# A change to a kernel

A Trainium2 kernel in raw Bass. Each change is traced through the code before it is run; then its result is given, and at the end why.

## The inputs

From the reference program:

~~~python
D_MODEL = 1024
BATCH = 1
SEQ = 1024
DEPTH = 1
CTX_LEN = 256
GRID_W = 64
D_MIX = D_MODEL
GLA_WIDTH = D_MIX // 2
CONV_WIDTH = D_MIX // 4
POOL_WIDTH = D_MIX - GLA_WIDTH - CONV_WIDTH
GLA_HEADS = 4
GLA_DV = GLA_WIDTH // GLA_HEADS
GLA_DK = GLA_DV // 2
GLA_KEY_WIDTH = GLA_HEADS * GLA_DK
GATE_RANK = 16
GATE_TAU = 16.0
CHUNK = 64
CONV_K = 3
CONV_HEADS = 4
POOL_WINDOWS = (2, 4, 8, 16)
POOL_GROUP = POOL_WIDTH // len(POOL_WINDOWS)
D_FF = 4 * D_MODEL
N_MOD = 6
EPS = 1e-6
Q_OFF = 0
K_OFF = Q_OFF + GLA_KEY_WIDTH
V_OFF = K_OFF + GLA_KEY_WIDTH
G_OFF = V_OFF + GLA_WIDTH
R_OFF = G_OFF + 2 * GATE_RANK
CB_OFF = R_OFF + GLA_WIDTH
CC_OFF = CB_OFF + CONV_WIDTH
CH_OFF = CC_OFF + CONV_WIDTH
P_OFF = CH_OFF + CONV_WIDTH
IN_COLS = P_OFF + POOL_WIDTH
kernel_name = 'hybrid_gla_conv_pool_dit_trunk'
_drawn_inputs = setup_inputs
def setup_inputs(seed: int = 0) -> dict:
    key = jax.random.key(seed)
    ks = jax.random.split(key, 20)
    f32 = jnp.float32
    nrm = lambda k, shape, s: jax.random.normal(k, shape, f32) * s
    return {
        'x': nrm(ks[0], (BATCH, SEQ, D_MODEL), 1.0),
        'c': nrm(ks[1], (BATCH, D_MODEL), 1.0),
        'ctx': nrm(ks[2], (BATCH, CTX_LEN, D_MODEL), 1.0),
        'c_ctx': nrm(ks[3], (D_MODEL,), 1.0),
        'w_mod': nrm(ks[4], (DEPTH, D_MODEL, N_MOD * D_MODEL), 0.5 * D_MODEL ** -0.5),
        'b_mod': nrm(ks[5], (DEPTH, N_MOD * D_MODEL), 0.02),
        'norm1_w': 1.0 + nrm(ks[6], (DEPTH, D_MODEL), 0.02),
        'norm2_w': 1.0 + nrm(ks[7], (DEPTH, D_MODEL), 0.02),
        'w_in': nrm(ks[8], (DEPTH, D_MODEL, IN_COLS), D_MODEL ** -0.5),
        'gla_gate_w': nrm(ks[9], (DEPTH, 2, GATE_RANK, GLA_KEY_WIDTH), GATE_RANK ** -0.5),
        'gla_gate_b': jax.random.uniform(ks[10], (DEPTH, 2, GLA_KEY_WIDTH), f32, 1.0, 5.0),
        'gla_norm_w': 1.0 + nrm(ks[11], (DEPTH, GLA_DV), 0.02),
        'conv_w': nrm(ks[12], (DEPTH, CONV_K, CONV_WIDTH), CONV_K ** -0.5),
        'pool_w': nrm(ks[13], (DEPTH, len(POOL_WINDOWS), POOL_GROUP, POOL_GROUP), POOL_GROUP ** -0.5),
        'pool_scale': 1.0 + nrm(ks[14], (DEPTH, POOL_WIDTH), 0.02),
        'w_out': nrm(ks[15], (DEPTH, D_MIX, D_MODEL), D_MIX ** -0.5),
        'w_mlp1': nrm(ks[16], (DEPTH, D_MODEL, D_FF), D_MODEL ** -0.5),
        'w_mlp2': nrm(ks[17], (DEPTH, D_FF, D_MODEL), D_FF ** -0.5),
        'final_norm_w': 1.0 + nrm(ks[18], (D_MODEL,), 0.02),
    }
def setup_inputs(seed=0):
    import zlib
    import numpy as np
    out = dict(_drawn_inputs(seed))
    spreads = {}
    factors = {'norm1_w': 6.302,
     'norm2_w': 41.263,
     'gla_gate_w': 2.749,
     'gla_norm_w': 64.0,
     'pool_scale': 64.0,
     'final_norm_w': 8.427,
     'ctx': 5.58,
     'c_ctx': 8.0,
     'gla_gate_b': 3.481}
    for name, (base, spread) in spreads.items():
        noise = np.random.default_rng([zlib.crc32(name.encode()), seed]).standard_normal(out[name].shape)
        drawn = base * np.exp(spread * noise) if base else spread * noise
        out[name] = __import__('jax').numpy.asarray(drawn.astype(out[name].dtype))
    for name, factor in factors.items():
        out[name] = (out[name] * factor).astype(out[name].dtype)
    return out
~~~

## The kernel

This version passes the check below. Parts that the changes do not touch are left out, as marked.

~~~python
from contextlib import ExitStack
import concourse.bass as bass
from concourse import mybir
F32 = mybir.dt.float32
F32R = mybir.dt.float32r
U8 = mybir.dt.uint8
U32 = mybir.dt.uint32
ALU = mybir.AluOpType
ACT = mybir.ActivationFunctionType
P = 128
D = 1024
KT = D // P
# ... lines 13 to 29 left out
KIB = 1024
PROJ = ["V0", "V1", "V2", "V3", "K0", "K1", "Q0", "Q1", "P0", "P1", "CC0", "CH0", "CB0",
        "R0", "R1", "CC1", "CH1", "R2", "R3", "CB1"]
NPROJ = len(PROJ)
# ... lines 34 to 37 left out
T_OUT = NPROJ
T_MLP = T_OUT + KT
# ... lines 40 to 88 left out
for _t in range(NPROJ):
# ... lines 90 to 101 left out
def hybrid_trunk(nc, wstream, wg_in, wm1, wm2, xt, ct, small_in, gw_in, out):
    ctx = ExitStack()
    with ctx:
# ... lines 105 to 112 left out
        raw = at("raw", [P, 2, KT, P], F32, area(8 * KIB))
        w_hi = at("w_hi", [P, 2, KT, P], F32R, area(8 * KIB))
        w_lo = at("w_lo", [P, 2, KT, P], F32R, area(8 * KIB))
# ... lines 116 to 212 left out
        raw_loaded = [sem("raw_loaded0"), sem("raw_loaded1")]
# ... lines 214 to 219 left out
        hi_made = sem("hi_made")
        split_done = sem("split_done")
        tile_done = sem("tile_done")
# ... lines 223 to 291 left out
        def stream_free(t):
            return M_OF[PROJ[t]] + 1 if t < NPROJ else M_OUT + t - NPROJ + 1
# ... lines 294 to 304 left out
            return (yconv[:, k - 4, :] if k < 6 else ypool[:, k - 6, :]), (lambda ap: ap)
        def mix_parts(k):
            n = MIX_ORDER.index(k)
            return (early_hi[:, n, :], early_lo[:, n, :]) if n < 2 else (a_hi[:, k, :], a_lo[:, k, :])
        block = ctx.enter_context(nc.Block())
        @block.sync
        def _(sp):
            sp.dma_start(small[:, 0:NFIRST], small_in[:, 0:NFIRST]).then_inc(small_in_done, 16)
            def load_wmod(j):
                sp.dma_start(wmod[:, j, :, :].rearrange("p k c -> p (k c)"), wm1[j]).then_inc(wmod_loaded[j], 16)
            def load_tile(t):
                if t >= 2:
                    sp.wait_ge(split_done, t - 1)
                sp.dma_start(raw[:, t % 2, :, :].rearrange("p k c -> p (k c)"), wstream[t]).then_inc(raw_loaded[t % 2], 16)
            def load_mod(n):
                if n >= 2:
                    sp.wait_ge(mod_taken, n - 1)
                sp.dma_start(mbuf[:, n % 2, :], wm2[n // KT, n % KT]).then_inc(mbuf_loaded[n % 2], 16)
            load_wmod(0)
            sp.dma_start(xs[:, :, N:NA], ct).then_inc(ctx_loaded, 16)
            for k in range(KT):
                sp.dma_start(xs[:, k, 0:N], xt[k]).then_inc(x_loaded[k], 16)
                if k == 2:
                    load_wmod(1)
            load_wmod(2)
            sp.dma_start(wg[:, :, :].rearrange("p k c -> p (k c)"), wg_in).then_inc(wg_loaded, 16)
            load_tile(0)
            load_wmod(3)
            sp.dma_start(gw[:, :, :].rearrange("r h c -> r (h c)"), gw_in).then_inc(gw_loaded, 16)
            sp.dma_start(small[:, NFIRST:NSMALL], small_in[:, NFIRST:NSMALL]).then_inc(masks_loaded, 16)
            for t in range(1, 4):
                load_tile(t)
            sp.wait_ge(h1_lo, KT)
            slot = {n: KT * (j + 1) + 1 for j, part in enumerate(IN_GATES) for n in part}
            slot.update({n: q for q, n in MOD_SLOT.items()})
            loads = [(slot[max(n - 2, 0)], 0, load_mod, n) for n in range(4 * KT)]
            loads += [(KT * (t - 3) + 3, 1, load_tile, t) for t in range(4, T_OUT + 2)]
            for _, _, load, n in sorted(loads, key=lambda x: (x[0], x[1], x[3])):
                load(n)
            sp.wait_ge(o_done, 2 * HEADS)
            sp.dma_start(X[:, 0:4, :], xt[0:4].rearrange("k p n -> p k n")).then_inc(x2_loaded[0], 16)
            load_tile(T_OUT + 2)
            sp.wait_ge(lo_made, KT)
            sp.dma_start(X[:, 4:8, :], xt[4:8].rearrange("k p n -> p k n")).then_inc(x2_loaded[1], 16)
            load_tile(T_OUT + 3)
            with sp.Fori(T_OUT // 2 + 2, NSTREAM // 2) as i:
                for b in range(2):
                    sp.wait_ge(split_done, i * 2 + (b - 1))
                    sp.dma_start(raw[:, b, :, :].rearrange("p k c -> p (k c)"),
                                 wstream[bass.ds(i * 2 + b, 1)].rearrange("a p c -> p (a c)")).then_inc(raw_loaded[b], 16)
            for half in range(2):
                cols = slice(half * HALF, (half + 1) * HALF)
                for k in OUT_ORDER:
                    if k < OUT_DVE:
                        sp.wait_ge(out_made, half * OUT_DVE + k + 1)
                    else:
                        sp.wait_ge(out_made_act, half * (KT - OUT_DVE) + k - OUT_DVE + 1)
                    sp.dma_start(out[k][:, cols], X[:, k, cols]).then_inc(out_stored, 16)
            sp.wait_ge(out_stored, 16 * 2 * KT)
        @block.gpsimd
        def _(pool):
            link = chain(pool, pool_chain)
            pool.wait_ge(small_in_done, 16)
            link(pool.memset(gmask[:, :], 1))
            pool.memset(gmask[:, 0:N + 1:CH], 0).then_inc(masks_made, 1)
            pool.wait_ge(wg_loaded, 16)
            hi, lo = wg_parts[:, :, 0:2 * RANK], wg_parts[:, :, 2 * RANK:4 * RANK]
            link(pool.tensor_scalar(hi, wg[:, :, :], 1.0, None, ALU.mult))
            pool.tensor_tensor(lo, wg[:, :, :], hi.bitcast(F32), ALU.subtract).then_inc(wg_split, 1)
            def split(b, n, linked):
                pool.tensor_tensor(w_hi[:, b, :, :], raw[:, b, :, :], ones.unsqueeze(1).broadcast_to([P, KT, P]),
                                   ALU.mult).then_inc(linked, 1)
                pool.wait_ge(linked, n)
# ... lines 378 to 387 stand in the diff
                    pool.memset(a_f[:, :, :], 0.0)
                    pool.memset(a_b[:, :, :], 0.0)
                    pool.memset(upad[:, :, :], 0.0).then_inc(pads_made, 1)
                if t >= 2 and PROJ[t - 2] in ("P0", "P1"):
                    i = int(PROJ[t - 2][1])
                    pool.wait_ge(summed, i + 1)
                    pool.wait_ge(masks_loaded, 16)
                    y = ypool[:, i, :].rearrange("p (s t) -> p s t", t=SEG)
                    a = COLS["inv"][0] + i * SEG
                    link(pool.tensor_tensor(y, y, small[:, a:a + SEG].unsqueeze(1).broadcast_to([P, NSEG, SEG]), ALU.mult))
                    pool.tensor_tensor(y, y, upad[:, :, 9:9 + SEG], ALU.subtract).then_inc(pooled, 1)
                    if i == 1:
                        pool.wait_ge(pooled, 2)
                        pool.memset(zpad[:, :, :], 0.0).then_inc(pads_made, 1)
                if t == 0:
                    pool.wait_ge(rs1_made, 1)
                    for k in range(NORM1_DVE, KT):
                        pool.tensor_tensor(xs[:, k, :], xs[:, k, :], rs1[:, :], ALU.mult).then_inc(x_scaled_pool, 1)
                    pool.wait_ge(wg_split, 1)
                    link(pool.memset(pmask[:, :, :], 1))
                    pool.memset(pmask[:, :, 0], 0).then_inc(masks_made, 1)
            for t in (T_OUT, T_OUT + 1):
                pool.wait_ge(raw_loaded[t % 2], 16 * (t // 2 + 1))
                pool.wait_ge(tile_done, stream_free(t - 2))
                split(t % 2, t + 1, hi_made)
            def split_pairs(first, last):
                with pool.Fori(first, last) as i:
                    for b in range(2):
                        pool.wait_ge(raw_loaded[b], i * 16 + 16)
                        pool.wait_ge(tile_done, i * 2 + (b - 2 + M_OUT - T_OUT + 1))
                        split(b, i * 2 + (b + 1), hi_made)
            split_pairs(T_OUT // 2 + 1, T_MLP // 2)
            def scale_blocks(half):
                cols = slice(half * HALF, (half + 1) * HALF)
                pool.wait_ge(rs2_made, half + 1)
                for k in H2_POOL[half]:
                    pool.wait_ge(xg_made, xg_count(k, half))
                    pool.tensor_tensor(xg[:, k, cols], xg[:, k, cols], rs2[:, cols], ALU.mult).then_inc(h2_scaled_pool, 1)
            scale_blocks(0)
            for b in range(2):
                pool.wait_ge(raw_loaded[b], 16 * (T_MLP // 2 + 1))
                pool.wait_ge(tile_done, stream_free(T_MLP + b - 2))
                split(b, T_MLP + b + 1, hi_made)
            scale_blocks(1)
            split_pairs(T_MLP // 2 + 1, NSTREAM // 2)
            for half in range(2):
                cols = slice(half * HALF, (half + 1) * HALF)
                pool.wait_ge(rs3_made, half + 1)
                for k in range(OUT_DVE, KT):
                    pool.tensor_tensor(X[:, k, cols], X[:, k, cols], rs2[:, cols], ALU.mult).then_inc(out_scaled, 1)
        @block.tensor
        def _(pe):
            def of_a(k):
                return a_hi[:, k, :], a_lo[:, k, :]
            def of_h(k):
                return h_hi[:, k, :], h_lo[:, k, :]
            def product(bank, slot, parts, order=range(KT), ready=None, after=None):
                for n, k in enumerate(order):
                    if ready is not None:
                        ready(n, k)
                    first, last = n == 0, n == KT - 1
                    h, l = parts(k)
                    for w, x, begin, end in ((w_hi, h, first, False), (w_hi, l, False, False), (w_lo, h, False, last)):
                        for half in range(2):
                            ins = pe.matmul(main[:, bank, half * HALF:(half + 1) * HALF], w[:, slot, k, :],
                                            x[:, half * HALF:(half + 1) * HALF], start=begin, stop=end)
                    if after is not None and not last:
                        after(k)
                ins.then_inc(tile_done, 1)
            def half_product(bank, slot, parts, half, order=range(KT), ready=None, within=None):
                for n, k in enumerate(order):
                    if ready is not None:
                        ready(half, n)
                    if within is not None and n == 3:
                        within()
                    h, l = parts(k)
                    for w, x, begin, end in ((w_hi, h, n == 0, False), (w_hi, l, False, False),
                                             (w_lo, h, False, n == KT - 1)):
                        ins = pe.matmul(main[:, bank, half * HALF:(half + 1) * HALF], w[:, slot, k, :],
                                        x[:, half * HALF:(half + 1) * HALF], start=begin, stop=end)
                return ins
            def squares_summed(acc_made, nth, s_out, half):
                pe.wait_ge(acc_made, KT + half)
                cols = slice(half * HALF, (half + 1) * HALF)
                pe.matmul(sm[:, half, :], ones, acc2[:, cols], start=True, stop=False)
                pe.wait_ge(sq_last, 2 * nth + half + 1)
                pe.matmul(sm[:, half, :], ones, sq2[:, cols], start=False, stop=True).then_inc(s_out, 1)
            def context_product(m, w_h, w_l, rows):
                for k in range(KT):
                    for w, x, begin, end in ((w_h, c_hi, k == 0, False), (w_h, c_lo, False, False),
                                             (w_l, c_hi, False, k == KT - 1)):
                        ins = pe.matmul(ob[0:rows, (m % 2) * HALF:(m % 2) * HALF + NC], w(k), x[:, k, :],
                                        start=begin, stop=end)
                return ins
            def modulation_rows(j):
                s = S_OF[("rows", j)]
                if s >= 2:
# ... lines 485 to 601 left out
            def gate_products(j):
# ... lines 603 to 614 left out
                ins.then_inc(tile_done, 1)
            def first_products(k):
# ... lines 617 to 627 left out
                if end:
                    ins.then_inc(tile_done, 1)
                for w, x, c, b, e in ((w_hi, a_hi, c_hi, begin, False), (w_hi, a_lo, c_lo, False, False),
                                      (w_lo, a_hi, c_hi, False, end)):
                    ins = both(1, slice(0, P), w[:, 0, k, :], x, c, b, e)
                if end:
                    ins.then_inc(tile_done, 1)
            modulation_rows(2)
            pe.wait_ge(wg_split, 1)
            pe.wait_ge(split_done, 1)
# ... lines 638 to 646 left out
            for t, name in enumerate(PROJ[1:], 1):
                m = M_OF[name]
                pe.wait_ge(split_done, t + 1)
                if m <= M_OF["K1"]:
                    pe.wait_ge(*ctx_freed(m - 2))
                    context_product(m, lambda k: w_hi[:, t % 2, k, :], lambda k: w_lo[:, t % 2, k, :], P)
# ... lines 653 to 661 left out
            def out_pair(m_free, t_ready, first):
                for b in range(2):
                    pe.wait_ge(split_done, t_ready + b)
# ... lines 665 to 668 left out
            out_pair((M_OUT - 2) // 2 + 1, T_OUT + 1, True)
            with pe.Fori(1, KT // 2 - 1) as i:
                out_pair(i + ((M_OUT - 2) // 2 + 1), i * 2 + (T_OUT + 1), False)
            def last_pair(m_free, t_ready, acc_made, nth, s_out, parts, order=range(KT)):
                for b in range(2):
                    pe.wait_ge(split_done, t_ready + b)
                    pe.wait_ge(main_free[1 - b], m_free + b)
                    half_product(1 - b, b, parts, 0, order).then_inc(half_done, 1)
                half_product(1, 0, parts, 1, order,
                             within=lambda: squares_summed(acc_made, nth, s_out, 0)).then_inc(tile_done, 1)
                half_product(0, 1, parts, 1, order).then_inc(tile_done, 1)
            last_pair(KT // 2 - 1 + (M_OUT - 2) // 2 + 1, T_OUT + KT - 1, acc2_made, 0, sums2_done, mix_parts, MIX_ORDER)
            def mlp_pair(parts, m_free, t_ready, ready=None):
                for b in range(2):
                    pe.wait_ge(split_done, t_ready + b)
# ... lines 684 to 688 left out
            for b in range(2):
                pe.wait_ge(split_done, ready0 + b)
# ... lines 691 to 693 left out
            for b in range(2):
                half_product(1 - b, b, of_h, 1, H_ORDER, normed).then_inc(tile_done, 1)
# ... lines 696 to 715 left out
        def _(act):
# ... lines 717 to 730 left out
            def copy_rows(j):
# ... lines 732 to 735 left out
                act.activation(mrow[:, j % 2, :], sm[0:2, s % 2, :], ACT.Copy).then_inc(small_free[s % 2], 1)
# ... lines 737 to 747 left out
            for k in range(KT):
                act.wait_ge(h1_made, k + 1)
                act.activation(a_hi[:, k, :], xs[:, k, 0:N], ACT.Copy)
                act.activation(c_hi[:, k, :], xs[:, k, N:NA], ACT.Copy).then_inc(h1_hi, 1)
                if k in (0, 2):
                    copy_rows(2 + k // 2)
                if k == 4:
                    act.wait_ge(gw_loaded, 16)
                    act.activation(gw_parts[0:64, :, :], gw[0:64, :, :], ACT.Copy)
                    act.activation(gw_parts[96:128, :, :], gw[96:128, :, :], ACT.Copy)
                    act.activation(gw_hi[64:96, :, :], gw[64:96, :, :], ACT.Copy).then_inc(gw_rounded, 1)
            def v_to_tokens(h, i):
                s = S_OF[("vt", h, i)]
                act.wait_ge(small_done, s + 1)
                if i < 2:
                    act.activation(vtok[:, 4 * i:4 * i + 4, h * DV:(h + 1) * DV],
                                   sm[:, s % 2, :].rearrange("p (t e) -> p t e", t=4), ACT.Copy).then_inc(small_free[s % 2], 1)
                else:
                    act.activation(vct0[:, h * DV:(h + 1) * DV], sm[:, s % 2, 0:DV], ACT.Copy)
                    act.activation(vct1[:, h * DV:(h + 1) * DV], sm[:, s % 2, DV:2 * DV], ACT.Copy).then_inc(small_free[s % 2], 1)
            def k_to_tokens(h, i):
                s = S_OF[("kt", h, i)]
                act.wait_ge(small_done, s + 1)
                act.activation(ktok[:, h % 2, 4 * i:4 * i + 4, :], sm[:, s % 2, :].rearrange("p (t e) -> p t e", t=4),
                               ACT.Copy).then_inc(small_free[s % 2], 1)
            def kc_to_tokens(p):
                s = S_OF[("kc", p)]
                act.wait_ge(small_done, s + 1)
                act.activation(kctok[:, 2 * p:2 * p + 2, :, :], sm[:, s % 2, :].rearrange("p (h q e) -> p h q e", h=2, q=2),
                               ACT.Copy).then_inc(small_free[s % 2], 1)
            def updates(h, n):
                s = S_OF[("u", h, n)]
                if n == 0:
# ... lines 781 to 783 left out
                    act.activation(tst[0:DK, h % 2, 0, :], state[0:DK, h, :], ACT.Copy)
                    act.activation(tst[DK:P, h % 2, NCH - 1, :], state[DK:P, h, :], ACT.Copy)
# ... lines 786 to 789 left out
                act.activation(tst[0:DK, h % 2, c[a] + 1:c[b - 1] + 2:2, :], src[0:DK, a:b], ACT.Copy)
                a, b = (1, 4) if c[0] == 0 else (0, 4)
                act.activation(tst[DK:P, h % 2, c[a] - 1:c[b - 1]:2, :], src[DK:P, a:b], ACT.Copy).then_inc(small_free[s % 2], 1)
            def decay_states(h, i):
                act.wait_ge(states_made, 2 * (NCH - 1) * (h + 1))
                for n in range(8 * i, 8 * i + 8):
                    ins = act.activation(tst[:, h % 2, n, :], tst[:, h % 2, n, :], ACT.Copy, scale=decay[:, h, n:n + 1])
                ins.then_inc(states_decayed, 1)
            def outputs(h, i):
                if i == 1:
                    act.wait_ge(o_done, 2 * (h + 1))
                    act.wait_ge(summed, 2)
                    if h >= 1:
                        act.wait_ge(y_normed, h)
                    act.activation(sqo[:, :], ob[:, :], ACT.Square).then_inc(sqo_made, 1)
            def head_sums(h, i):
                s = S_OF[("ns", h, i)]
                act.wait_ge(small_done, s + 1)
                half = slice(i * HALF, (i + 1) * HALF)
                rsqrt(rso[:, half], sm[:, s % 2, :], DV, rso_made, small_freed(s))
            def pool_product(i, half):
                s = S_OF[("pl", i, half)]
                act.wait_ge(small_done, s + 1)
                act.activation(ypool[:, i, half * HALF:(half + 1) * HALF], sm[:, s % 2, :], ACT.Copy,
                               scale=one_col("ps", i)).then_inc(small_free[s % 2], 1)
            jobs = {"vt": v_to_tokens, "kt": k_to_tokens, "kc": kc_to_tokens, "u": updates, "mx": decay_states, "O": outputs,
                    "ns": head_sums, "pl": pool_product}
            def after_g():
                act.wait_ge(tile_done, 1)
                act.wait_ge(h1_made, KT)
                act.activation(zsb[0:32, 0:N], main[0:32, 0, :], ACT.Copy)
                act.activation(zsb[0:32, N:NA], ob[0:32, 0:NC], ACT.Copy).then_inc(z_copied, 1)
            def after_v(h, m):
                if h >= 1:
                    act.wait_ge(small_done, S_OF[("vt", h - 1, 2)] + 1)
                act.activation(vtmp[:, N:NA], ob[:, (m % 2) * HALF:(m % 2) * HALF + NC], ACT.Copy).then_inc(ctx_free[m % 2], 1)
                if h == 0:
                    act.wait_ge(z_copied, 1)
                    act.activation(zsb[64:96, :], zsb[0:32, :].bitcast(F32), ACT.Copy).then_inc(z_copied, 1)
                act.activation(vtmp[:, 0:N], main[:, m % 2, :], ACT.Copy).then_inc(main_free[m % 2], 1)
            def gates(j):
                m = M_OF[f"g{j}"]
                act.wait_ge(gate_min, j + 1)
                act.activation(t2[:, 0:N], main[:, m % 2, :], ACT.Abs, bias=one_col("gb", j)).then_inc(main_free[m % 2], 1)
                act.activation(t2[:, N:NA], ob[:, (m % 2) * HALF:(m % 2) * HALF + NC], ACT.Abs,
                               bias=one_col("gb", j)).then_inc(ctx_free[m % 2], 1)
                act.wait_ge(*main_freed(m))
                act.wait_ge(*ctx_freed(m))
                link(act.activation(t2[:, :], t2[:, :], ACT.Exp, scale=-1.0))
                act.activation(t2[:, :], t2[:, :], ACT.Ln, bias=col("one")).then_inc(gate_log, 1)
            def decays(j):
                act.wait_ge(gate_dif, j + 1)
                act.activation(decay[:, j, :], t2[:, CH - 1:N:CH], ACT.Exp, scale=1.0 / TAU)
                link(act.activation(qe[:, j, :], ku[:, j, :], ACT.Exp, scale=-1.0 / TAU))
                act.activation(ku[:, j, :], ku[:, j, :], ACT.Exp, scale=1.0 / TAU)
                act.activation(kuc[:, j, :], kuc[:, j, :], ACT.Exp, scale=1.0 / TAU).then_inc(gate_exp, 1)
            def after_p(i, m):
                act.wait_ge(pads_made, 1)
                if i == 1:
                    act.wait_ge(pooled, 1)
                act.activation(upad[:, :, 9:9 + SEG], main[:, m % 2, :].rearrange("p (s t) -> p s t", t=SEG),
                               ACT.Copy).then_inc(main_free[m % 2], 1)
            def after_cc(i, m):
                act.wait_ge(pads_made, 2)
                if i == 1:
                    act.wait_ge(*main_freed(M_OF["CB0"]))
                act.activation(zpad[:, :, 1:1 + SEG], main[:, m % 2, :].rearrange("p (s t) -> p s t", t=SEG),
                               ACT.Copy).then_inc(main_free[m % 2], 1)
            def after_r(h, m):
                act.wait_ge(pads_made, 2)
                if h >= 1:
                    act.wait_ge(y_gated, h)
                link(act.activation(rsig[:, :], main[:, m % 2, :], ACT.Abs))
                link(act.activation(rsig[:, :], rsig[:, :], ACT.Exp, scale=-1.0))
                act.activation(rsig[:, :], rsig[:, :], ACT.Ln, bias=col("one")).then_inc(r_log, 1)
# ... lines 865 to 873 stand in the diff
                            jobs[job[0]](*job[1:])
                        if job == ("vt", HEADS - 1, 0):
                            decays(HEADS - 1)
                m, i = M_OF[name], int(name[-1])
                if name[:-1] in ("V", "P", "CC", "R"):
                    act.wait_ge(tile_done, m + 1)
                    {"V": after_v, "P": after_p, "CC": after_cc, "R": after_r}[name[:-1]](i, m)
                if name[:-1] == "V":
                    if i >= 1:
                        decays(i - 1)
                    gates(i)
            for n, k in enumerate(MIX_ORDER):
                if n == 0:
                    act.wait_ge(o_done, 2 * HEADS)
                if n == 2:
                    act.wait_ge(tile_done, M_OUT)
                if k < 4:
                    act.wait_ge(y_gated, k + 1)
                elif k < 6:
                    act.wait_ge(*main_freed(M_OF[f"CB{k - 4}"]))
                src, shape = mix_block(k)
                act.activation(shape(mix_parts(k)[0]), src, ACT.Copy).then_inc(mix_hi, 1)
            def residual_squares(m0, acc_made, sq_made, nth, sums_done, rs_made, between, after):
                def square(i, b):
                    act.wait_ge(main_free[1 - b], i + ((m0 + b) // 2 + 1))
                    act.wait_ge(acc_made, i * 2 + (b + 1))
                    xk = X[:, bass.ds(i * 2 + b, 1), :]
                    act.activation(sq2[:, :].unsqueeze(1), xk, ACT.Square).then_inc(sq_made, 1)
                    if nth == 0:
                        act.activation(xg[:, bass.ds(i * 2 + b, 1), :], xk, ACT.Copy,
                                       scale=gain2[:, bass.ds(i * 2 + b, 1)]).then_inc(xg_made, 1)
                with act.Fori(0, KT // 2 - 1) as i:
                    for b in range(2):
                        square(i, b)
                def square_half(k, half, s_out):
                    cols = slice(half * HALF, (half + 1) * HALF)
                    act.activation(sq2[:, cols], X[:, k, cols], ACT.Square).then_inc(s_out, 1)
                def scale_half(k, half):
                    if nth == 0:
                        cols = slice(half * HALF, (half + 1) * HALF)
                        act.activation(xg[:, k, cols], X[:, k, cols], ACT.Copy, scale=gain2[:, k:k + 1]).then_inc(xg_made, 1)
                act.wait_ge(acc_made, KT - 1)
                act.wait_ge(res_half, 2 * nth + 1)
                square_half(KT - 2, 0, sq_made)
                scale_half(KT - 2, 0)
                act.wait_ge(acc_made, KT)
                act.wait_ge(res_half, 2 * nth + 2)
                square_half(KT - 1, 0, sq_last)
                scale_half(KT - 1, 0)
                act.wait_ge(sums_done, 1)
                rsqrt(rs2[:, 0:HALF], sm[:, 0, :], D, rs_made)
                act.wait_ge(main_free[1], (m0 + KT - 2) // 2 + 1)
                square_half(KT - 2, 1, sq_made)
                scale_half(KT - 2, 1)
                between()
                act.wait_ge(acc_made, KT + 1)
                act.wait_ge(main_free[0], (m0 + KT - 1) // 2 + 1)
                square_half(KT - 1, 1, sq_last)
                after()
                scale_half(KT - 1, 1)
                act.wait_ge(sums_done, 2)
                rsqrt(rs2[:, HALF:N], sm[:, 1, :], D, rs_made)
            def high(half, k):
                if k in H2_POOL[half]:
                    act.wait_ge(h2_scaled_pool, half * len(H2_POOL[0]) + H2_POOL[half].index(k) + 1)
                else:
                    act.wait_ge(h2_scaled, half * len(H2_DVE[0]) + H2_DVE[half].index(k) + 1)
                cols = slice(half * HALF, (half + 1) * HALF)
                act.activation(h_hi[:, k, cols], xg[:, k, cols], ACT.Identity, bias=mods[:, 1, k:k + 1]).then_inc(hid_hi, 1)
            def early_highs():
                for k in H_ORDER[:4]:
                    high(0, k)
                act.wait_ge(tile_done, M_OUT + KT)
# ... lines 947 to 953 left out
            def hidden(c):
                with act.Fori(0, KT // 2) as j:
                    for b in range(2):
                        act.wait_ge(tile_done, j * 2 + (c * (2 * KT) + (M_MLP + b + 1)))
# ... lines 958 to 965 left out
            def scale_out(half):
                cols = slice(half * HALF, (half + 1) * HALF)
                for k in range(OUT_DVE, KT):
                    act.wait_ge(out_scaled, half * (KT - OUT_DVE) + k - OUT_DVE + 1)
                    act.activation(X[:, k, cols], X[:, k, cols], ACT.Copy, scale=one_col("fw", k)).then_inc(out_made_act, 1)
# ... lines 971 to 974 left out
        def _(dve):
            link = chain(dve, dve_chain)
            tt, ts, stt = dve.tensor_tensor, dve.tensor_scalar, dve.scalar_tensor_tensor
# ... lines 978 to 980 left out
            tt(silu_c[:, :], csig[:, :], col("cc"), ALU.mult).then_inc(c_ready, 1)
# ... lines 982 to 992 left out
            for k in range(KT - 1):
# ... lines 994 to 996 left out
                else:
                    ins = tt(acc1[:, :], acc1[:, :], sq1[:, k % 2, :], ALU.add)
# ... lines 999 to 1002 left out
            def low1(k):
                dve.wait_ge(h1_hi, k + 1)
                dve.wait_ge(small_done, S_OF[("rows", 2 + k // 4)] + 1)
                tt(a_lo[:, k, :], xs[:, k, 0:N], a_hi[:, k, :].bitcast(F32), ALU.subtract)
                tt(c_lo[:, k, :], xs[:, k, N:NA], c_hi[:, k, :].bitcast(F32), ALU.subtract).then_inc(h1_lo, 1)
            modulation(1)
            dve.wait_ge(rs1_made, 1)
            last = tt(xs[:, 0, :], xs[:, 0, :], rs1[:, :], ALU.mult)
            for j in range(KT):
# ... lines 1012 to 1021 left out
                if j < NORM1_DVE - 1:
                    last = tt(xs[:, j + 1, :], xs[:, j + 1, :], rs1[:, :], ALU.mult)
# ... lines 1024 to 1026 left out
            tt(gw_parts[64:96, :, :], gw[64:96, :, :], gw_hi[64:96, :, :].bitcast(F32), ALU.subtract).then_inc(gw_split, 1)
            low1(KT - 1)
            dve.wait_ge(tile_done, 1)
# ... lines 1030 to 1032 left out
            tt(zsb[32:64, 0:N], main[0:32, 0, :], zsb[0:32, 0:N].bitcast(F32), ALU.subtract).then_inc(main_free[0], 1)
            tt(zsb[32:64, N:NA], ob[0:32, 0:NC], zsb[0:32, N:NA].bitcast(F32), ALU.subtract).then_inc(ctx_free[0], 1)
# ... lines 1035 to 1052 left out
            def scores(h, i, d):
# ... lines 1054 to 1060 left out
                if d == 1:
                    if 2 * h + i >= 1:
                        dve.wait_ge(o_done, 2 * h + i)
                    tt(a_sum[:, :, :], a_f[:, :, :], a_b[:, :, :], ALU.add).then_inc(a_ready, 1)
                    dve.wait_ge(a_ready, 2 * h + i + 1)
            def head_sums(h, i):
                if i == 1:
                    dve.wait_ge(rso_made, 2 * (h + 1))
                    tt(y_gla(h), by_tile(ob[:, :]), by_tile(rso[:, :]), ALU.mult).then_inc(y_normed, 1)
                    dve.wait_ge(y_normed, h + 1)
            def mod_product(g):
# ... lines 1072 to 1074 left out
                tt(mods[:, g, :], sm[:, s % 2, 0:KT], small[:, a:a + KT], ALU.add).then_inc(small_free[s % 2], 1)
# ... lines 1076 to 1079 left out
            def gates(j):
                m = M_OF[f"g{j}"]
                dve.wait_ge(tile_done, m + 1)
# ... lines 1083 to 1089 left out
                link(tt(t1[:, :], t1[:, :], t2[:, :], ALU.subtract))
# ... lines 1091 to 1095 left out
                tt(ku[f, j, :].rearrange("p (n t) -> p n t", t=CH), chunks[:, :, CH - 1:CH].broadcast_to([DK, NCH, CH]),
                   chunks, ALU.subtract)
                ts(kuc[f, j, :], t2[f, N:NA], -1.0, t2[f, NA - 1:NA], ALU.mult, ALU.add)
                tt(ku[b, j, :], t2[b, 0:N], t1[b, 0:N], ALU.subtract)
                tt(kuc[b, j, :], t2[b, N:NA], t1[b, N:NA], ALU.subtract).then_inc(gate_dif, 1)
                dve.wait_ge(gate_dif, j + 1)
            def add_modulation(n):
                g, k = n // KT, n % KT
                dve.wait_ge(mbuf_loaded[n % 2], 16 * (n // 2 + 1))
                if k == 0:
                    if g >= 1:
                        dve.wait_ge(small_done, S_OF[("md", g - 1)] + 1)
                    ins = ts(macc[:, :], mbuf[:, n % 2, :], silu_c[:, 2 * k:2 * k + 1], None, ALU.mult)
                else:
                    dve.wait_ge(mod_taken, n)
                    ins = stt(out=macc[:, :], in0=mbuf[:, n % 2, :], scalar=silu_c[:, 2 * k:2 * k + 1],
                              in1=macc[:, :], op0=ALU.mult, op1=ALU.add)
                ins.then_inc(mod_taken, 1)
            def halves(p):
                return [(2 * p + hh, slice(hh * DK, (hh + 1) * DK), slice(d * DK, (d + 1) * DK))
                        for hh in range(2) for d in range(2)]
            def after_k(p, m):
                dve.wait_ge(gate_exp, 2 * p + 2)
                for h, rows, place in halves(p):
                    ins = tt(ku[place, h, :], main[rows, m % 2, :], ku[place, h, :], ALU.mult)
                ins.then_inc(main_free[m % 2], 1)
                for h, rows, place in halves(p):
                    ins = tt(kuc[place, h, :], ob[rows, (m % 2) * HALF:(m % 2) * HALF + NC], kuc[place, h, :], ALU.mult)
                ins.then_inc(ctx_free[m % 2], 1)
            def after_q(p, m):
                for h, rows, place in halves(p):
                    ins = stt(out=qe[place, h, :], in0=main[rows, m % 2, :], scalar=float(DK) ** -0.5,
                              in1=qe[place, h, :], op0=ALU.mult, op1=ALU.mult)
                ins.then_inc(main_free[m % 2], 1)
            def after_p(i, m):
                dve.wait_ge(*main_freed(m))
                dve.wait_ge(masks_made, 2)
                if i == 1:
                    dve.wait_ge(summed, 1)
                link(dve.tensor_tensor_scan(out=cpad[:, :, :].rearrange("p s t -> p (s t)"),
                                            data0=pmask[:, :, :].rearrange("p s t -> p (s t)"),
                                            data1=upad[:, :, :].rearrange("p s t -> p (s t)"), initial=0.0,
                                            op0=ALU.mult, op1=ALU.add))
                y = ypool[:, i, :].rearrange("p (s t) -> p s t", t=SEG)
                for r in range(2):
                    rows, w = slice(64 * r, 64 * r + 64), WINDOWS[2 * i + r]
                    last = tt(y[rows], cpad[rows, :, 8 + w // 2:8 + w // 2 + SEG], cpad[rows, :, 8 - w // 2:8 - w // 2 + SEG],
                              ALU.subtract)
                last.then_inc(summed, 1)
            def after_ch(i, m):
                dve.wait_ge(*main_freed(M_OF[f"CC{i}"]))
                z = zpad[:, :, 1:1 + SEG]
                tt(z, z, main[:, m % 2, :].rearrange("p (s t) -> p s t", t=SEG), ALU.mult).then_inc(main_free[m % 2], 1)
                dve.wait_ge(*main_freed(m))
                y = yconv[:, i, :].rearrange("p (s t) -> p s t", t=SEG)
                link(ts(y, zpad[:, :, 0:SEG], one_col("cw", 3 * i), None, ALU.mult))
                for j in (1, 2):
                    link(stt(out=y, in0=zpad[:, :, j:j + SEG], scalar=one_col("cw", 3 * i + j), in1=y,
                             op0=ALU.mult, op1=ALU.add))
            def after_cb(i, m):
                tt(yconv[:, i, :], main[:, m % 2, :], yconv[:, i, :], ALU.mult).then_inc(main_free[m % 2], 1)
            def log_sigmoid(h):
                m = M_OF[f"R{h}"]
                dve.wait_ge(tile_done, m + 1)
                dve.wait_ge(r_log, h + 1)
                stt(out=rsig[:, :], in0=main[:, m % 2, :], scalar=0.0, in1=rsig[:, :], op0=ALU.min,
                    op1=ALU.subtract).then_inc(r_min, 1)
            def gated(h):
                m = M_OF[f"R{h}"]
                dve.wait_ge(r_sig, h + 1)
                tt(rsig[:, :], main[:, m % 2, :], rsig[:, :], ALU.mult).then_inc(main_free[m % 2], 1)
                dve.wait_ge(*main_freed(m))
                stt(out=y_gla(h), in0=y_gla(h), scalar=col("gnw"), in1=by_tile(rsig[:, :]), op0=ALU.mult,
                    op1=ALU.mult).then_inc(y_gated, 1)
            def low_mix(n):
                dve.wait_ge(mix_hi, n + 1)
# ... lines 1172 to 1180 stand in the diff
                            jobs[job[0]](*job[1:])
                    if KT * t + k in MOD_SLOT:
                        add_modulation(MOD_SLOT[KT * t + k])
                m, i = M_OF[name], int(name[-1])
                if name == "P0":
                    dve.wait_ge(pads_made, 1)
                if name == "CB1":
                    low_mix(0)
                    low_mix(1)
                if name[:-1] in after:
                    dve.wait_ge(tile_done, m + 1)
                    after[name[:-1]](i, m)
                if name[:-1] == "V":
                    gates(i)
            for n in range(2, KT):
                low_mix(n)
            def residual(m0, g, acc_made, sq_made, nth, between, after):
                dve.memset(acc2[:, :], 0.0).then_inc(acc_made, 1)
                dve.wait_ge(acc_made, 1)
                def add(i, b):
                    dve.wait_ge(tile_done, i * 2 + (m0 + b + 1))
                    xk = X[:, bass.ds(i * 2 + b, 1), :]
                    stt(out=xk, in0=main[:, 1 - b:2 - b, :], scalar=mods[:, g, bass.ds(i * 2 + b, 1)], in1=xk,
                        op0=ALU.mult, op1=ALU.add).then_inc(main_free[1 - b], 1)
                    dve.wait_ge(sq_made, i * 2 + (b + 1))
                    tt(acc2[:, :], acc2[:, :], sq2[:, :], ALU.add).then_inc(acc_made, 1)
                    dve.wait_ge(acc_made, i * 2 + (b + 2))
                with dve.Fori(0, KT // 2 - 1) as i:
                    for b in range(2):
                        add(i, b)
                def add_half(k, half, s_out):
                    cols = slice(half * HALF, (half + 1) * HALF)
                    stt(out=X[:, k, cols], in0=main[:, (k + 1) % 2, cols], scalar=mods[:, g, k:k + 1], in1=X[:, k, cols],
                        op0=ALU.mult, op1=ALU.add).then_inc(s_out, 1)
                def sum_half(half):
                    cols = slice(half * HALF, (half + 1) * HALF)
                    dve.wait_ge(sq_made, KT - 1 + half)
                    tt(acc2[:, cols], acc2[:, cols], sq2[:, cols], ALU.add).then_inc(acc_made, 1)
                dve.wait_ge(half_done, 2 * nth + 1)
                add_half(KT - 2, 0, res_half)
                sum_half(0)
                dve.wait_ge(half_done, 2 * nth + 2)
                add_half(KT - 1, 0, res_half)
                between()
                dve.wait_ge(tile_done, m0 + KT - 1)
                add_half(KT - 2, 1, main_free[1])
                sum_half(1)
                after()
                dve.wait_ge(tile_done, m0 + KT)
                add_half(KT - 1, 1, main_free[0])
            dve.wait_ge(x2_loaded[0], 16)
            dve.wait_ge(x2_loaded[1], 16)
            def scale(half, k):
                cols = slice(half * HALF, (half + 1) * HALF)
                dve.wait_ge(xg_made, xg_count(k, half))
                tt(xg[:, k, cols], xg[:, k, cols], rs2[:, cols], ALU.mult).then_inc(h2_scaled, 1)
            def low(half, n):
                k = H_ORDER[n]
                cols = slice(half * HALF, (half + 1) * HALF)
                dve.wait_ge(hid_hi, half * KT + n + 1)
                stt(out=h_lo[:, k, cols], in0=xg[:, k, cols], scalar=mods[:, 1, k:k + 1],
                    in1=h_hi[:, k, cols].bitcast(F32), op0=ALU.add, op1=ALU.subtract).then_inc(lo_made, 1)
            def first_blocks():
                dve.wait_ge(rs2_made, 1)
                for k in H2_DVE[0][:2]:
                    scale(0, k)
            def next_blocks():
                for n, k in enumerate(H2_DVE[0][2:5]):
                    scale(0, k)
                    low(0, n)
                low(0, 3)
            residual(M_OUT, 0, acc2_made, sq2_made, 0, first_blocks, next_blocks)
            for k in H2_DVE[0][5:]:
# ... lines 1254 to 1265 left out
            def hidden(c):
                with dve.Fori(0, KT // 2) as j:
                    for b in range(2):
                        dve.wait_ge(hid_hi, j * 2 + (c * KT + (2 * KT + b + 1)))
                        r = relu[:, b:b + 1, :]
                        tt(r, r, r, ALU.mult).then_inc(hid_sq, 1)
                        dve.wait_ge(hid_sq, j * 2 + (c * KT + (b + 1)))
                        tt(a_lo[:, bass.ds(j * 2 + b, 1), :], r, a_hi[:, bass.ds(j * 2 + b, 1), :].bitcast(F32),
                           ALU.subtract).then_inc(lo_made, 1)
            with dve.Fori(0, NFC - 1) as c:
                hidden(c)
                with dve.Fori(0, KT // 2) as j:
                    for b in range(2):
                        dve.wait_ge(tile_done, j * 2 + c * (2 * KT) + (M_MLP + KT + b + 1))
# ... lines 1280 to 1358 left out
~~~

## The check

Each version is built for the chip and then run in the instruction-level simulator with its race detector on. The run must end, and the outputs must be finite and agree with the reference within bounds. A version can fail by a data race, a semaphore race, a deadlock, NaN or inf, wrong values, a read of memory that it has not written, or a refusal by the build. The simulator fills memory that was never written with NaN and refuses most reads of bytes that still belong to an earlier tile.

## Change 1, to the kernel above

~~~diff
--- before.py
+++ after.py
@@ -378,10 +378,9 @@
                 pool.tensor_tensor(w_lo[:, b, :, :], raw[:, b, :, :], w_hi[:, b, :, :].bitcast(F32),
                                    ALU.subtract).then_inc(split_done, 1)
             for t in range(NPROJ):
-                pool.wait_ge(raw_loaded[t % 2], 16 * (t // 2 + 1))
-                if t >= 2:
-                    pool.wait_ge(tile_done, stream_free(t - 2))
-                split(t % 2, t + 1, hi_made)
+                if t < 2:
+                    pool.wait_ge(raw_loaded[t % 2], 16 * (t // 2 + 1))
+                    split(t % 2, t + 1, hi_made)
                 if PROJ[t] == "P0":
                     pool.wait_ge(small_done, S_OF[("cs", 1)] + 1)
                     pool.wait_ge(gate_exp, HEADS)
@@ -865,9 +864,16 @@
             def sigmoid(h):
                 act.wait_ge(r_min, h + 1)
                 act.activation(rsig[:, :], rsig[:, :], ACT.Exp).then_inc(r_sig, 1)
+            def weight_high(t):
+                act.wait_ge(raw_loaded[t % 2], 16 * (t // 2 + 1))
+                act.wait_ge(tile_done, stream_free(t - 2))
+                act.wait_ge(split_done, t)
+                act.activation(w_hi[:, t % 2, :, :], raw[:, t % 2, :, :], ACT.Copy).then_inc(hi_made, 1)
             jobs["rl"] = sigmoid
             after_g()
             for t, name in enumerate(PROJ):
+                if 2 <= t + 1 < NPROJ:
+                    weight_high(t + 1)
                 for k in range(KT):
                     for job in PLAN.get((t, k), ()):
                         if job[0] in jobs:
@@ -1172,9 +1178,15 @@
                 src, shape = mix_block(MIX_ORDER[n])
                 hi, lo = mix_parts(MIX_ORDER[n])
                 tt(shape(lo), src, shape(hi.bitcast(F32)), ALU.subtract).then_inc(lo_made, 1)
+            def weight_low(t):
+                dve.wait_ge(hi_made, t + 1)
+                tt(w_lo[:, t % 2, :, :], raw[:, t % 2, :, :], w_hi[:, t % 2, :, :].bitcast(F32),
+                   ALU.subtract).then_inc(split_done, 1)
             jobs.update({"rl": log_sigmoid, "rg": gated})
             after = {"K": after_k, "Q": after_q, "P": after_p, "CH": after_ch, "CB": after_cb}
             for t, name in enumerate(PROJ):
+                if 2 <= t + 1 < NPROJ:
+                    weight_low(t + 1)
                 for k in range(KT):
                     for job in PLAN.get((t, k), ()):
                         if job[0] in jobs:
~~~

### Trace

1. The hunks, in order.
 - Pool loop over `range(NPROJ)`: `split` and its waits now run only for t = 0, 1. For t = 2..19 the waits on `raw_loaded` and `tile_done`, the inner `pool.wait_ge(linked, n)` and the `hi_made` and `split_done` increments leave Pool.
 - ACT: new `weight_high(t)` waits on `raw_loaded[t % 2]`, `tile_done` and `split_done`, copies `raw` into `w_hi` and increments `hi_made`. It is called as `weight_high(t + 1)` at the top of trip t, for tiles 2..19.
 - DVE: new `weight_low(t)` waits on `hi_made`, writes `w_lo` from `raw` and `w_hi` and increments `split_done`. It is called the same way.

2. Operands. ACT already writes float32r tiles through a Copy: `act.activation(a_hi[:, k, :], xs[:, k, 0:N], ACT.Copy)`, whose result DVE reads as `a_hi[:, k, :].bitcast(F32)`. The new operands are SBUF, 128 partitions × 1024 elements, all starting at partition 0. The DVE subtract has both SBUF inputs in one quadrant. No buffer is added.

3. Counts. Pool gives `hi_made` 1, 2 and `split_done` 1, 2. ACT gives `hi_made` 3..20 for tiles 2..19, and DVE gives `split_done` 3..20. After tile t both stand at t + 1, matching `dve.wait_ge(hi_made, t + 1)` and `pe.wait_ge(split_done, t + 1)`. `T_OUT` = 20, so Pool resumes with n = 21.

4. Handover from Pool to ACT and DVE at tile 2. `weight_high(2)` waits for `raw_loaded[0] >= 32`, `tile_done >= M_OF["V0"] + 1` and `split_done >= 2`. The last value is Pool's `w_lo` of tile 1, which follows Pool's own `wait_ge(hi_made, 2)`. So ACT's increment to 3 comes after Pool's two, and DVE's `split_done` 3 comes after `hi_made >= 3`. The `split_done >= 2` wait closes the start.

5. Slot reuse, middle trip, tile 10, slot 0. ACT waits for `raw_loaded[0] >= 96`, for `tile_done >= stream_free(8)` (PE's reads of slot 0) and for `split_done >= 10` (DVE's read of `w_hi` for tile 8 gave 9). DVE's write of `w_lo` follows `hi_made >= 11`, and so follows PE's reads too. SP refills `raw[:, 0]` with tile 12 after `split_done >= 11`, which is DVE's subtract of tile 10, itself after ACT's read. Both readers of `raw` are covered.

6. Can the new waits form a cycle? At the top of trip t, ACT needs PE's product t − 1 and tile t + 1 loaded. Product t − 1 needs `split_done >= t`, from DVE at the top of its trip t − 2, and frees from trips up to t − 1. For V tiles ACT had already waited for `tile_done >= m + 1` at the end of trip t − 1. SP's `load_tile(t + 1)` needs `split_done >= t` and is sorted at slot `KT * (t - 2) + 3`, behind modulation loads tied to earlier DVE slots. `M_OF`, `PLAN`, `MOD_SLOT` and lines 653 to 661 are left out, and the printed lines show no cycle.

7. Handover back to Pool at tile 20. The unchanged lines are `pool.wait_ge(raw_loaded[0], 176)`, `pool.wait_ge(tile_done, stream_free(18))` and `split(0, 21, hi_made)`. Before the change, Pool's own wait on `hi_made` inside `split` ordered this split after tile 19's high part. Is Pool's `hi_made` increment still after ACT's for tile 19?
 - `load_tile(20)` waits for `split_done >= 19`, which is tile 18's low part only.
 - `tile_done >= stream_free(18)` is the end of R3's product, which needed `split_done >= 19`.
 - `weight_high(19)`, at the top of ACT's trip 18, waits for `tile_done >= stream_free(17)` and `split_done >= 19`. Neither Pool wait depends on its increment by a printed line.
 - One indirect tie would be a PE wait inside product 18 on an ACT job of `PLAN` for trip 18, which ACT issues after `weight_high(19)`. Those lines are left out.

8. If no such tie exists, `hi_made` can go from 19 to 20 by Pool's write of slot 0. Then `dve.wait_ge(hi_made, 20)` in `weight_low(19)` is met by either engine's increment, and DVE could read `w_hi[:, 1]` before ACT writes it. `pool.wait_ge(hi_made, 21)` needs both increments and is sound. If a tie exists, `hi_made` is ordered and the question moves to `split_done`.

9. `split_done` at the same place. Pool's `w_lo` for tile 20 waits only for `hi_made >= 21`, and DVE's `weight_low(19)` waits only for `hi_made >= 20`. The increments meant as 20 (DVE) and 21 (Pool) have no printed wait between them. `pe.wait_ge(split_done, 20)` for CB1, and SP's `load_tile(21)` on `split_done >= 20`, can each be met by Pool's increment. PE would then read `w_lo[:, 1]` unwritten for tile 19, or SP would overwrite `raw[:, 1]` under DVE's read. Again only an unseen PE wait on a later DVE job of trip 18 would order them. Tile 21 is safe: `stream_free(19)` follows product 19, and `raw_loaded[1] >= 176` follows the load.

10. Other Pool work that lost its waits.
 - The t == 0 block keeps split 0 in front of it and waits on `rs1_made` and `wg_split`.
 - The P0 block (t = 8) clears `a_f`, `a_b` and `upad` after `small_done >= S_OF[("cs", 1)] + 1` and `gate_exp >= HEADS`. It has lost `tile_done >= stream_free(6)` (Q0) and the split of tile 8.
 - The pooling blocks (t = 10, 11) keep `summed`, `masks_loaded` and `pooled`. The `zpad` memset follows `pooled >= 2` and has lost `tile_done >= stream_free(9)`, but `summed >= 2` follows DVE's wait on P1's `tile_done`, so that order stays.
 - Whether `a_f`, `a_b` or `upad` share bytes with an earlier tile whose last reader only the removed waits covered depends on the allocation lines, which are left out.

11. Neighbours. ACT's new copy follows work such as `after_v`, `gates` or `after_r` and shares no buffer with it. DVE's subtract follows `after[...]` or `gates` on other tiles. PE reads `w_hi` after `split_done`, which is chained behind `hi_made`.

12. Weighing. The start handover and the steady state are closed by `act.wait_ge(split_done, t)` and `dve.wait_ge(hi_made, t + 1)`. The end handover has no matching line on Pool: its increments of `hi_made` and `split_done` for tile 20 are unordered by any printed wait against ACT's and DVE's for tile 19, and waits at the value 20 on both semaphores can be met by either. In the likely schedule ACT and DVE increment first, so the data comes out right, and the detector meets the ambiguity at Pool's increment. A data race at the P0 memsets would come earlier but rests on unseen layout. A pass needs unseen PE waits that tie product 18 to DVE. The forecast is a semaphore race on `hi_made` at tiles 19 and 20.

Verdict before the run: it fails with a semaphore race (chance of passing: 30 in 100).

### Result

The version failed with a semaphore race.

~~~text
SemaphoreRace: Pool (I-349) increments semaphore 130:hi_made from 20 to 21 and is not ordered after DVE (I-5562)'s wait for it >= 20, which can be met by Activation (I-4482) (incremented it to 20) and also by this update: on hardware the wait may pass after either.
~~~

## Trying a fix

Steps 7 to 9: Pool's update to 21 is `split(0, 21, hi_made)` for tile 20; Activation's to 20 is `weight_high(19)`; DVE waits in `weight_low(19)`. Pool needs a wait for `split_done >= 20`, whose last increment follows DVE's wait; this also orders Pool's `split_done` update.

~~~diff
--- before.py
+++ after.py
@@ -406,4 +406,5 @@
                     link(pool.memset(pmask[:, :, :], 1))
                     pool.memset(pmask[:, :, 0], 0).then_inc(masks_made, 1)
+            pool.wait_ge(split_done, NPROJ)
             for t in (T_OUT, T_OUT + 1):
                 pool.wait_ge(raw_loaded[t % 2], 16 * (t // 2 + 1))
~~~

DVE raises `split_done` to 20 only after its wait for `hi_made >= 20`, so both of Pool's increments to 21 are ordered. PE's and SP's waits at 20 then have their counted increments before Pool's. No printed ACT or DVE work up to trip 18 needs Pool's tile 20, so no cycle shows. The remaining risk is a later access among left-out lines that relied on Pool's former waits; that risk looks small. Chance of passing: 86 in 100.

The patched version passed the check.

The run confirms that the wait ends the reported race with no second fault; the patched version was not run on a chip. The patch cures the fault and keeps the whole change. It holds Pool's high part of tile 20 until DVE's low part of tile 19 is done. A narrower place, not tried, is `hi_made >= 20` before that high part and `split_done >= 20` before the low part.

## Why change 1 failed

The deciding rule is the one behind the message: an increment that a `>=` wait does not count, but that could also meet it, must be ordered after that wait, or after the increments that the wait counted. Pool's had neither order. Before the change the `T_OUT` loop was safe because Pool alone incremented `hi_made` and waited on it inside `split`.

On a chip, Pool incrementing first would let DVE read `w_hi[:, 1]` still holding tile 17 (not run). Whether left-out PE waits exclude that order is not printed.

The trace in hindsight. Steps 7 and 8 decided it, naming `hi_made`, the value 20 and all three engines.

Step 9's "Tile 21 is safe" does not follow from its reasons: product 19 and `load_tile(21)` both wait on `split_done >= 20`, the wait that step had just shown Pool could meet. By the printed waits it becomes safe with the repair; whether a left-out PE wait already holds product 19 back is not printed. Step 11's chain from `split_done` back to `hi_made` does not protect tile 19 either: if Pool's increment releases DVE, `split_done` can reach 20 before ACT writes `w_hi[:, 1]`, and only a left-out PE wait could then keep PE from reading it too early.

Steps 6, 8 and 10 rested on left-out lines. The result shows that the tie step 8 left open does not order Pool's increment for the checker. The patched version keeps the change's own waits and the P0 memsets as they were, so in the simulator step 6's cycle and step 10's race did not occur.

To carry over. When part of a counted sequence moves to other engines, check both handovers. When an engine resumes incrementing a shared semaphore, each `>=` wait that does not count its increment, but that this increment could also meet, must come before that increment, or the increments that the wait does count must. The order may come from a wait on that semaphore or through other waits.
